# A change to a kernel

A Trainium2 kernel in raw Bass. Each change is traced through the code before it is run; then its result is given, and at the end why.

## The inputs

From the reference program:

~~~python
D_MODEL = 1024
BATCH = 1
SEQ = 256
DEPTH = 2
N_MIXERS = 4
D_FF = 2816
N_MOD = 9
EPS = 1e-6
Q_BLOCK = 128
GRID_W = 64
POOL_WINDOWS = (2, 4, 8, 16)
N_POOL = len(POOL_WINDOWS)
POOL_GROUP = D_MODEL // N_POOL
DIFF_HEADS = 8
DIFF_HEAD_DIM = D_MODEL // DIFF_HEADS // 2
DIFF_V_DIM = 2 * DIFF_HEAD_DIM
ROPE_THETA = 500000.0
ROT_DIM = DIFF_HEAD_DIM // 4
GQA_HEADS = 8
GQA_KV_HEADS = 2
GQA_HEAD_DIM = D_MODEL // GQA_HEADS
GQA_GROUP = GQA_HEADS // GQA_KV_HEADS
GQA_Q_DIM = GQA_HEADS * GQA_HEAD_DIM
GQA_KV_DIM = GQA_KV_HEADS * GQA_HEAD_DIM
AXIAL_THETA = 10000.0
AXIAL_DIM = GQA_HEAD_DIM // 2
CONV_WIDTH = 3
DEPTH_2 = 1
A_HEADS = 8
A_HEAD_DIM = 64
A_WIDTH = A_HEADS * A_HEAD_DIM
MOBA_BLOCK = 256
MOBA_TOPK = 3
MOBA_QCHUNK = 32
ROPE_THETA_2 = 10000.0
B_HEADS = 4
B_HEAD_DIM = 128
B_WIDTH = B_HEADS * B_HEAD_DIM
MLSTM_CHUNK = 64
CONV_WIDTH_2 = 4
D_FF_2 = ((8 * D_MODEL + 3 * 256 - 1) // (3 * 256)) * 256
NORM_EPS = 1e-6
IN_WIDTH = sum(IN_SIZES)
def setup_inputs(seed=0):
    out = dict(first_inputs(seed))
    for name, value in second_inputs(seed + 1).items():
        if name != "x":
            out[name + "_2"] = value
    return out
def setup_inputs(seed=0):
    import zlib
    import numpy as np
    out = dict(_drawn_inputs(seed))
    spreads = {}
    factors = {'norm_mix_g_2': 5.071,
     'b_igate_2': 200.0,
     'mlstm_norm_g_2': 23.625,
     'norm_ffn_g_2': 11.063,
     'norm_final_g_2': 21.585}
    for name, (base, spread) in spreads.items():
        noise = np.random.default_rng([zlib.crc32(name.encode()), seed]).standard_normal(out[name].shape)
        drawn = base * np.exp(spread * noise) if base else spread * noise
        out[name] = __import__('jax').numpy.asarray(drawn.astype(out[name].dtype))
    for name, factor in factors.items():
        out[name] = (out[name] * factor).astype(out[name].dtype)
    return out
~~~

## The kernel

This version passes the check below. Parts that the changes do not touch are left out, as marked.

~~~python
import math
from collections import namedtuple
from contextlib import ExitStack
import numpy as np
import concourse.bass as bass
from concourse import mybir
F32 = mybir.dt.float32
F32R = mybir.dt.float32r
ALU = mybir.AluOpType
ACT = mybir.ActivationFunctionType
AX = mybir.AxisListType
P = 128
D = 1024
S = 256
TB = S // P
KT = D // P
FF = 2816
EPS = 1e-6
# ... lines 19 to 26 left out
A, B, T, M = 4, 5, 6, 7
# ... lines 28 to 37 left out
    def __init__(self, first, i=None, per=0):
        self.first, self.i, self.per = first, i, per
        self.at = first if i is None else i * per + first
# ... lines 41 to 48 left out
    def next(self, name):
        n = self.n.get(name, 0)
        self.n[name] = n + 1
        if self.i is None:
            return Nth(n)
        return Nth(n, self.i, self.per[name])
    def seen(self, name):
        n = self.n.get(name, 0)
        return n if self.i is None else self.i * self.per[name] + n
# ... lines 58 to 99 left out
def build(nc, d, out):
    ctx = ExitStack()
    def sb(name, cols, dt=F32, parts=P):
        return ctx.enter_context(nc.sbuf_tensor(name, [parts, cols], dt))
    def sem(name):
        return ctx.enter_context(nc.semaphore(name))
    with ctx:
        ps = ctx.enter_context(nc.psum_tensor("ps", [P, 8, BLK], F32))
# ... lines 108 to 110 left out
        xres = sb("xres", TB * D)
        nthi = sb("nthi", KT * S, F32R)
        ntlo = sb("ntlo", KT * S, F32R)
        xn = sb("xn", TB * D)
        gate = sb("gate", D)
        hthi = sb("hthi", 2 * 2 * S, F32R)
        htlo = sb("htlo", 2 * 2 * S, F32R)
# ... lines 118 to 130 stand in the diff
        x = xres[:, :].rearrange("p (t n) -> p t n", t=TB)
        xnt = xn[:, :].rearrange("p (t n) -> p t n", t=TB)
        nth = nthi[:, :].rearrange("p (k s) -> p k s", k=KT)
# ... lines 134 to 141 stand in the diff
        def mod_cols(layer, v):
            at = (layer * NMOD + v) * KT
            return modc[:, at:at + KT]
# ... lines 145 to 154 left out
        def halves(buf, at):
# ... lines 156 to 159 left out
        prow = ar.take(P)
        brow = [ar.take(P, 72) for _ in range(2)]
        row = arena[:, 9984 - D:9984]
        ar = Arena()
        ar.at = 4 * MCH * 2 + MCH + TB * FFW
# ... lines 165 to 198 left out
        ar.at = rest
# ... lines 200 to 214 left out
        w_hi, w_lo, w_used = sem("w_hi"), sem("w_lo"), sem("w_used")
        filled = {b: sem(f"filled{b}") for b in (A, B, T, M)}
        xt_done, xn_dve, xn_act = sem("xt_done"), sem("xn_dve"), sem("xn_act")
        drained = {b: sem(f"drained{b}") for b in (A, B, T, M)}
# ... lines 219 to 224 left out
        first_landed = [[sem(f"first_landed{i}{h}") for h in range(2)] for i in range(4)]
        first_used = sem("first_used")
        c_landed, g_ready = sem("c_landed"), sem("g_ready")
# ... lines 228 to 233 stand in the diff
        row_landed, band_landed, attn_landed, mix_landed, late_landed = (
            sem("row_landed"), sem("band_landed"), sem("attn_landed"), sem("mix_landed"), sem("late_landed"))
        consts_set, cact_ready = sem("consts_set"), sem("cact_ready")
# ... lines 237 to 249 left out
        gated, gab_ready, pick_landed = sem("gated"), sem("gab_ready"), sem("pick_landed")
# ... lines 251 to 276 left out
        START = {"ffn0": 0, "pool": 33, "ffn1": 34, "ffn2": 67, "qkv": 100, "wo": 112, "ffn3": 116, "in": 149,
# ... lines 278 to 294 left out
        class Chain:
            def __init__(self, eng, s):
                self.eng, self.s, self.n = eng, s, 0
            def link(self, ins):
                ins.then_inc(self.s, 1)
                self.n += 1
            def wait(self):
                self.eng.wait_ge(self.s, self.n)
        def broadcast(row, n):
            return row.rearrange("(a n) -> a n", a=1).to_broadcast([P, n])
        @block.sync
        def _(sp):
# ... lines 307 to 313 left out
            def load_gu(w, j, k0, behind=()):
# ... lines 315 to 317 left out
                for s, count in behind:
                    sp.wait_ge(s, count)
                for g in range(2):
                    sp.dma_start(dst[:, :, g, :], src[:, k0:k0 + 4, g, bass.ds(j * FFW, FFW)]).then_inc(landed, 16)
# ... lines 322 to 360 left out
            sp.dma_start(cact[:, :], d["c_cols"]).then_inc(c_landed, 16)
            sp.dma_start(ident[:, :], d["ident"]).then_inc(ident_landed, 16)
            sp.dma_start(x, d["x"][0].rearrange("(t p) n -> p t n", p=P)).then_inc(x_landed, 16)
            sp.dma_start(prow[0:48, :], d["norm_g"].rearrange("l j (k p) -> (l j k) p", p=P)).then_inc(prm_landed, 16)
            sp.dma_start(prow[48:56, :], d["c"].rearrange("a (k p) -> (a k) p", p=P)).then_inc(prm_landed, 16)
            sp.dma_start(prow[56:64, :], d["norm_mix_g_2"].rearrange("a (k p) -> (a k) p", p=P)).then_inc(prm_landed, 16)
# ... lines 367 to 372 stand in the diff
            matrix(pool_pieces)
            ffn(1)
# ... lines 375 to 383 left out
            for t in range(TB):
                sp.wait_ge(y_ready, t + 1)
                sp.dma_start(out[0, t * P:(t + 1) * P, :], xnt[:, t, :]).then_inc(out_done, 16)
            sp.wait_ge(out_done, 16 * TB)
        @block.tensor
        def _(pe):
# ... lines 390 to 406 left out
            def columns(between=None):
                o = [None, None]
                for h in range(2):
# ... lines 410 to 416 left out
                    mm.then_inc(w_used, 1)
# ... lines 418 to 430 left out
                return mm
            def down_piece():
# ... lines 433 to 447 stand in the diff
                    for h in range(2):
# ... lines 449 to 457 stand in the diff
                        turned(1, h, first)
                        block_half(o, 1, h, w[b][h]).then_inc(w_used, 1)
                    if b == 0 and between:
                        between()
# ... lines 462 to 513 left out
            def turn_join(blocks=(0, 1)):
                for t in blocks:
                    j = n.next("join").at
                    if j < TB:
                        pe.wait_ge(rdiag_ready, j + 1)
                    for h in range(2):
                        if j >= TB:
                            pe.wait_ge(xs_ready, 2 * (j - TB) + h + 1)
                        for q in range(4):
                            o, c = ps[:, 2 * t + h, q * P:(q + 1) * P], slice((4 * h + q) * P, (4 * h + q + 1) * P)
                            if j >= TB:
                                mm = pe.transpose(o, xnt[:, t, c], ident[:, :])
                            else:
                                mm = pe.matmul(o, x[:, t, c], rdiag[:, t * P:(t + 1) * P], start=True, stop=True)
                        mm.then_inc(xt_done, 1)
# ... lines 529 to 613 left out
            def ffn_steps(f):
                def step(par, between=None, middle=None, behind=None):
# ... lines 616 to 621 left out
                    down_block(w, 1 - par, 1, False, False).then_inc(w_used, 1)
# ... lines 623 to 637 left out
            def ffn(f, gated):
# ... lines 639 to 655 left out
                d9 = down_piece()
# ... lines 657 to 661 left out
                if gated is not None:
                    gate_rows(gated, (B, M))
                d10 = down_piece()
                pe.wait_ge(drained[T], n.seen(T))
                down_block(d10, 0, 0, False, True).then_inc(sums_done, 1)
                down_block(d8, 0, 1, False, False).then_inc(w_used, 1)
                if MOD_LAST[f]:
                    sum_chunk()
# ... lines 670 to 681 stand in the diff
                o = [bank(A), bank(B), bank(T), ps[:, 1, :]]
                for t in range(TB):
                    for g in range(4):
# ... lines 685 to 712 left out
                mm.then_inc(w_used, 1)
# ... lines 714 to 870 left out
            def second_mix():
# ... lines 872 to 899 left out
                def turn_gates():
                    pe.wait_ge(gated, 1)
# ... lines 902 to 927 left out
                def first_convolved():
                    gate_products()
# ... lines 930 to 936 stand in the diff
                turn_conv(3, B)
                turn_gates()
# ... lines 939 to 1021 left out
                for c in range(2):
# ... lines 1023 to 1031 left out
                    mm.then_inc(w_used, 1)
# ... lines 1033 to 1036 left out
                for c in range(2):
# ... lines 1038 to 1045 left out
                    mm.then_inc(w_used, 1)
                pe.wait_ge(merged, 2)
                for t in range(TB):
                    for h in range(2):
                        turn_half(xnt, t, h)
                whole_onto_sums(n.next("turned").at)
# ... lines 1052 to 1058 stand in the diff
            pe.transpose(o[:, 128:200], brow[0][:, :], ident[0:72, 0:72])
            pe.transpose(o[:, 256:328], brow[1][:, :], ident[0:72, 0:72]).then_inc(filled[A], 1)
            pe.wait_ge(consts_set, 3)
            turn_row(gate[0:1, :])
            turn_join((0,))
            sum_chunk()
            turn_join((1,))
# ... lines 1066 to 1075 left out
        def _(act):
            n = Tally()
            own = Chain(act, act_chain)
            def make_hi():
                p = n.next("piece")
                act.wait_ge(raw_landed[p.first % RAW], p.lap(RAW) * 32 + 32)
                if p.i is not None or p.first >= RING:
                    act.wait_ge(w_used, p.back(RING - 2))
                s, r = p.first % RING, p.first % RAW
                nc.scalar.activation(whi[:, s * PIECE:(s + 1) * PIECE], raw[:, r * PIECE:(r + 1) * PIECE],
                                     ACT.Copy).then_inc(w_hi, 1)
            def split(k):
                for _ in range(k):
                    make_hi()
# ... lines 1090 to 1098 left out
            def full_at(b, p):
                n.next(b)
                act.wait_ge(w_used, p + 2)
                return ps[:, b, :]
            def full_with_piece(b, pieces_behind):
                n.next(b)
                act.wait_ge(w_used, n.seen("piece") - (pieces_behind - 1))
                return ps[:, b, :]
            def gated_half(j, o):
                nc.scalar.activation(sil[:, j, :], o[:, 0:FFW], ACT.Silu).then_inc(silu_done, 1)
# ... lines 1109 to 1111 left out
            def inner_hi(par):
                o = full(T)
                nc.scalar.activation(hthi[:, par * BLK:(par + 1) * BLK], o, ACT.Copy).then_inc(ht_hi, 1)
            def one_hi(par, t):
                o = full(T)
                nc.scalar.activation(hth[:, par, :, t * P:(t + 1) * P], o[:, 0:FFW].rearrange("p (k s) -> p k s", k=2), ACT.Copy)\
                  .then_inc(ht_hi, 1)
# ... lines 1119 to 1128 left out
            def gate_row(h, b, scale):
                o = full(b)
                nc.scalar.activation(gate[:, h * BLK:(h + 1) * BLK], o, ACT.Copy, scale=scale).then_inc(drained[b], 1)
            def squares(t):
                q = n.next("squares")
                act.wait_ge(x_ready, q.at + 1)
                junk = ps[:, 2 * t:2 * t + 2, :].rearrange("p b n -> p (b n)")
                nc.scalar.activation(junk, x[:, t, :], ACT.Square, accum_out=ss[:, t:t + 1]).then_inc(sq_done, 1)
            def second_half(t, j, g_cols, shift):
                act.wait_ge(xt_done, 4 * j + 2 * t + 2)
                if t == 0:
                    act.wait_ge(g_ready, j + 2)
                for q in range(4):
                    k = 4 + q
                    e = nc.scalar.activation(xnt[:, t, k * P:(k + 1) * P], ps[:, 2 * t + 1, q * P:(q + 1) * P],
                                             ACT.Identity, scale=g_cols[:, k:k + 1],
                                             bias=0.0 if shift is None else shift[:, k:k + 1])
                e.then_inc(xn_act, 1)
            def x_hi(t, j):
                for h in range(2):
                    act.wait_ge((xn_dve, xn_act)[h], 2 * j + t + 1)
# ... lines 1150 to 1191 stand in the diff
                gated_half(0, full(A))
                split(1)
                one_hi(0, 0)
                second_half(1, j, g_cols, shift)
                x_hi(1, j)
                gated_half(1, full(B))
                one_hi(1, 0)
# ... lines 1199 to 1206 left out
            def scaled_tiles(k0, j):
                act.wait_ge(g_ready, j)
                g_cols, shift = scol, mod_cols(0, 0)
# ... lines 1210 to 1213 left out
            def half_hi(t, h):
                act.wait_ge((xn_dve, xn_act)[t], h + 1)
                nc.scalar.activation(nth[:, 4 * h:4 * h + 4, t * P:(t + 1) * P],
                                     xnt[:, t, h * BLK:(h + 1) * BLK].rearrange("p (k s) -> p k s", k=4), ACT.Copy).then_inc(nt_hi, 1)
# ... lines 1218 to 1257 left out
            def turned_half_hi(t, h, b):
                o = full(b)
                nc.scalar.activation(nth[:, 4 * h:4 * h + 4, t * P:(t + 1) * P],
                                     o.rearrange("p (k s) -> p k s", k=4), ACT.Copy).then_inc(nt_hi, 1)
# ... lines 1262 to 1268 left out
            def keep_row(dst):
                o = full(M)
                nc.scalar.activation(dst, o[0:1, :], ACT.Copy).then_inc(drained[M], 1)
# ... lines 1272 to 1289 left out
            def ffn(f, j, cols_, gated):
# ... lines 1291 to 1294 left out
                ffn_steps(f)
                split(3)
                inner()
# ... lines 1298 to 1307 stand in the diff
                    act.wait_ge(shift_landed, 16)
                    act.wait_ge(pcols_ready, 1)
                    for k in range(KT):
                        nc.scalar.activation(mixed[:, k, :], mixed[:, k, :], ACT.Copy, scale=mod_cols(0, 3)[:, k:k + 1])\
                          .then_inc(shift_ready, 1)
                return START[f"ffn{f}"] + 29
            def scaled_band(t):
                act.wait_ge(rstd_done, TB + t + 1)
                nc.scalar.activation(band[:, 2:4, t, :], band[:, 2:4, t, :], ACT.Copy, scale=rstd[:, t:t + 1]).then_inc(band_s, 1)
            def pool():
# ... lines 1318 to 1327 left out
                row = n.next("gate")
                act.wait_ge(gate_used, 2 * row.at)
# ... lines 1330 to 1336 left out
            def diff_attention(j, g_cols, shift):
                def keep(b, t, o):
                    nc.scalar.activation(qkv[:, t, 0:BLK], o, ACT.Copy).then_inc(drained[A], 1)
                def block(b):
                    act.wait_ge(qkv_full, b + 1)
                    c0 = qkv_cols[b + 2]
                    nc.scalar.activation(qkv[:, 0, c0:c0 + BLK], ps[:, (b + 1) % 2, :], ACT.Copy).then_inc(qkv_read[0], 1)
                def turned_qk(h):
                    o = full(T)
                    nc.scalar.activation(qkT[:, h % 2, 0:S], o[:, 0:S], ACT.Copy, scale=HD1 ** -0.5)
                    nc.scalar.activation(qkT[:, h % 2, S:2 * S], o[:, S:2 * S], ACT.Copy).then_inc(drained[T], 1)
# ... lines 1348 to 1401 left out
                for t in range(TB):
                    act.wait_ge(early_turned, t + 1)
                    nc.scalar.activation(nth[:, 0:4, t * P:(t + 1) * P], ps[:, 2 * t + 1, :].rearrange("p (k s) -> p k s", k=4),
                                         ACT.Copy).then_inc(nt_hi, 1)
# ... lines 1406 to 1419 left out
                row = n.next("gate")
                act.wait_ge(gate_used, 2 * row.at)
# ... lines 1422 to 1427 left out
            def second_mix(j, g_cols):
                def keep(b, t, o):
# ... lines 1430 to 1435 stand in the diff
                def convolved(first, last):
                    for i in range(first, last):
# ... lines 1438 to 1440 left out
                def block(b, dst, func=ACT.Copy):
                    act.wait_ge(blk_full, b + 1)
                    nc.scalar.activation(dst, ps[:, (b + 1) % 2, :], func).then_inc(blk_read[0], 1)
                def others(b, dst, func=ACT.Copy):
                    act.wait_ge(w_used, START["in"] + 2 * b + 7)
# ... lines 1446 to 1457 left out
                own.wait()
                own.link(nc.scalar.activation(r0, r0, ACT.Exp, scale=-1.0))
                own.wait()
# ... lines 1461 to 1470 left out
                nc.scalar.activation(r1, r1, ACT.Exp, scale=-1.0).then_inc(rows_done, 1)
# ... lines 1472 to 1474 left out
                def decays(h):
                    pass_by(T, A)
                    act.wait_ge(decay_in, h + 1)
                    nc.scalar.activation(decay, decay, ACT.Exp, scale=-1.0).then_inc(decay_out, 1)
# ... lines 1479 to 1509 left out
                for h in range(HA + 1):
# ... lines 1511 to 1515 left out
                    if h:
# ... lines 1517 to 1520 left out
                        nc.scalar.activation(p[:, 0:P], ps[:, A, 0:P], ACT.Exp, bias=top[:, c:c + 1],
                                             accum_out=total[:, c:c + 1])
                        nc.scalar.activation(p[:, P:3 * P], ps[:, A, P:3 * P], ACT.Exp, bias=top[:, c + 1:c + 2],
                                             accum_out=total[:, c + 1:c + 2]).then_inc(drained[A], 1)
# ... lines 1525 to 1531 left out
                        nc.scalar.activation(paT, o[:, 0:3 * P], ACT.Copy).then_inc(drained[M], 1)
# ... lines 1533 to 1555 left out
            norm = scol, mod_cols(0, 0)
# ... lines 1557 to 1563 left out
            norm = scol, mod_cols(0, 6)
            j = join(*norm, (0, 0, 0, 1))
            at = ffn(1, j, norm, True)
            norm = scol, mod_cols(1, 0)
            j = join(*norm, (2, 1, 1, 0), tail=at)
            at = ffn(2, j, norm, True)
            norm = scol, mod_cols(1, 3)
            j = join(*norm, (2, 1, 1, 0), tail=at)
            diff_attention(j, *norm)
# ... lines 1573 to 1580 stand in the diff
            at = ffn(4, j, norm, False)
            squares(0)
            gated_half(1, full_at(B, at + 1))
            one_hi(0, 1)
            squares(1)
        @block.vector
        def _(dve):
# ... lines 1588 to 1597 left out
            def split(k):
                for _ in range(k):
                    make_lo()
# ... lines 1601 to 1609 left out
            def full_at(b, p):
                n.next(b)
                dve.wait_ge(w_used, p + 2)
                return ps[:, b, :]
# ... lines 1614 to 1647 left out
            def product(j, b):
                s = n.next("silu")
                dve.wait_ge(silu_done, s.at + 1)
                v.tensor_tensor(sil[:, j, :], sil[:, j, :], ps[:, b, FFW:2 * FFW], ALU.mult).then_inc(drained[b], 1)
# ... lines 1652 to 1662 left out
            def one_lo(par, t):
                n.next(T)
                dve.wait_ge(ht_hi, n.next("inner").at + 1)
                v.tensor_tensor(htl[:, par, :, t * P:(t + 1) * P], ps[:, T, 0:FFW].rearrange("p (k s) -> p k s", k=2),
                                hth[:, par, :, t * P:(t + 1) * P].bitcast(F32), ALU.subtract).then_inc(drained[T], 1)
# ... lines 1668 to 1798 left out
            def ffn(f, j, cols_, gated):
# ... lines 1800 to 1804 left out
                if f == 0:
                    norm_cols(norm_col(0, 1), mod_cols(0, 4))
                    v.engine_nop().then_inc(pcols_ready, 1)
# ... lines 1808 to 1811 left out
                c = MOD_NINTH[f] and add_chunk(halves=(0,))
                inner()
                split(1)
# ... lines 1815 to 1820 stand in the diff
                    keep_turned(chunk_at(*MOD_NINTH[f]))
                one_lo(0, 0)
                if MOD_LAST[f]:
                    add_chunk()
                if gated:
                    pass_by(M, B)
            def joined(t, last, gated=(M, B)):
                s = n.next(f"sums {t}")
                if t == 0:
                    dve.wait_ge(sums_done, s.at + 1)
                else:
                    dve.wait_ge(w_used, last + 2)
                o = ps[:, 2 * t:2 * t + 2, :].rearrange("p b n -> p (b n)")
                if gated:
                    if t == 0:
                        for b in gated:
                            dve.wait_ge(drained[b], n.seen(b))
                    v.tensor_tensor(xnt[:, t, :], o, gate[:, :], ALU.mult).then_inc(sums_read[t], 1)
                    dve.wait_ge(sums_read[t], s.at + 1)
                    v.engine_nop().then_inc(gate_used, 1)
                    v.tensor_tensor(x[:, t, :], x[:, t, :], xnt[:, t, :], ALU.add).then_inc(x_ready, 1)
                else:
                    v.tensor_tensor(x[:, t, :], x[:, t, :], o, ALU.add).then_inc(sums_read[t], 1)
# ... lines 1844 to 1857 stand in the diff
                own.wait()
            def first_half(t, j, g_cols, shift):
                dve.wait_ge(xt_done, 4 * j + 2 * t + 1)
                for k in range(4):
                    e = v.tensor_scalar(xnt[:, t, k * P:(k + 1) * P], ps[:, 2 * t, k * P:(k + 1) * P],
                                        g_cols[:, k:k + 1], None if shift is None else shift[:, k:k + 1],
                                        ALU.mult, *(() if shift is None else (ALU.add,)))
                e.then_inc(xn_dve, 1)
            def x_lo(t, halves=(0, 1)):
                for h in halves:
                    dve.wait_ge(nt_hi, n.next("turned half").at + 1)
                    at = nth[:, 4 * h:4 * h + 4, t * P:(t + 1) * P]
                    v.tensor_tensor(ntl[:, 4 * h:4 * h + 4, t * P:(t + 1) * P],
                                    xnt[:, t, h * BLK:(h + 1) * BLK].rearrange("p (k s) -> p k s", k=4),
                                    at.bitcast(F32), ALU.subtract).then_inc(nt_lo, 1)
            def pool_join(g_cols, shift, scale, last):
                j = n.next("join").at
                norm_cols(g_cols, scale)
                v.engine_nop().then_inc(g_ready, 1)
                joined(0, last, (M, M))
                joined(1, last, (M, M))
                dve.wait_ge(rstd_done, n.next("rstd").at + 1)
                n.next("rstd")
                split(1)
                first_half(0, j, scol[:, :], shift)
# ... lines 1883 to 1889 stand in the diff
                    g_cols = scol[:, :]
# ... lines 1891 to 1918 stand in the diff
                split(1)
                x_lo(1)
# ... lines 1921 to 1923 left out
                keep(1, 1, full_at(B, p + 3))
                split(1)
            def turned_half_lo(t, h, b):
# ... lines 1927 to 1932 left out
                v.engine_nop().then_inc(drained[b], 1)
# ... lines 1934 to 1937 left out
            def scaled_band(t):
                dve.wait_ge(rstd_done, n.next("rstd").at + 1)
                v.tensor_scalar(band[:, 0:2, t, :], band[:, 0:2, t, :], rstd[:, t:t + 1], None, ALU.mult).then_inc(band_v, 1)
            def mix(g):
# ... lines 1942 to 1944 left out
                for k in (2 * g, 2 * g + 1):
                    v.scalar_tensor_tensor(mixed[:, k, :], o[:, (k % 2) * S:(k % 2 + 1) * S], scol[:, k:k + 1], mixed[:, k, :],
                                           ALU.mult, ALU.add).then_inc(pool_mixed, 1)
                if g < 3:
                    dve.wait_ge(pool_mixed, 2 * g + 2)
                    v.engine_nop().then_inc(drained[(A, B, T)[g]], 1)
# ... lines 1951 to 2074 left out
            def second_mix(j, cols_):
                def keep(b, t, o):
                    v.tensor_copy(convin[:, b, t, :], o).then_inc(drained[B], 1)
                def others(b, dst):
                    dve.wait_ge(w_used, START["in"] + 2 * b + 7)
# ... lines 2080 to 2088 stand in the diff
                o = full(M)
                dve.wait_ge(mix_landed, 16 * 4)
# ... lines 2091 to 2096 stand in the diff
                own.wait()
                there = []
                for b in (T, A):
                    pass_by(b)
                    there.append((b, n.seen(b)))
                def convolve(first, last):
                    for i in range(first, last):
# ... lines 2104 to 2106 left out
                        for tap in range(4):
                            g = cols[:, C_CONV + 8 * tap + k:C_CONV + 8 * tap + k + 1]
                            src = pads[k][:, tap:tap + S]
                            if tap == 0:
                                own.link(v.tensor_scalar(qkc[:, k, :], src, g, None, ALU.mult))
                                own.wait()
                            elif tap < 3:
                                own.link(v.scalar_tensor_tensor(qkc[:, k, :], src, g, qkc[:, k, :], ALU.mult, ALU.add))
                                own.wait()
# ... lines 2116 to 2133 left out
                own.wait()
                own.link(v.tensor_tensor(r1, r1, r0, ALU.subtract))
                own.wait()
                own.link(v.tensor_tensor_scan(r2, ones[0:4, 0:1].to_broadcast([4, S]), r1, 0.0, ALU.mult, ALU.add))
                own.wait()
                own.link(v.tensor_tensor(r3, i_row, r2, ALU.subtract))
                own.wait()
                v.engine_nop().then_inc(drained[A], 1)
                own.link(v.tensor_tensor_scan(r0, r3, r3, 0.0, ALU.max, ALU.max))
                own.wait()
# ... lines 2144 to 2271 left out
                for c in range(2):
                    split(1)
                    sig = gab[:, :, c * BLK:(c + 1) * BLK]
                    for t, b in enumerate((A, B)):
# ... lines 2276 to 2280 left out
                        own.wait()
                        v.engine_nop().then_inc(drained[b], 1)
# ... lines 2283 to 2285 left out
                own.wait()
                for t in range(TB):
                    v.engine_nop().then_inc(merged, 1)
                turned_lo()
                split(2)
            v.engine_nop().then_inc(w_lo, 1)
            dve.wait_ge(x_landed, 16)
            for t in range(TB):
                v.engine_nop().then_inc(x_ready, 1)
# ... lines 2295 to 2299 left out
            v.tensor_copy(cols[:, :], o[:, 0:NROWS]).then_inc(cols_copied, 1)
            v.tensor_copy(modb[:, 0:72], o[:, 128:200]).then_inc(cols_copied, 1)
            v.tensor_copy(modb[:, 72:144], o[:, 256:328]).then_inc(cols_copied, 1)
            v.engine_nop().then_inc(drained[A], 1)
# ... lines 2304 to 2310 left out
            j, norm = n.next("join").at, (scol[:, :], mod_cols(0, 0))
            ffn(0, j, norm, True)
            pool()
            j, norm = pool_join(**normed(0, 2), last=START["ffn1"] - 1)
            ffn(1, j, norm, True)
            j, norm = join(**normed(1, 0), splits=(2, 1, 1), last=START["ffn2"] - 1, tail=True)
            ffn(2, j, norm, True)
            j, norm = join(**normed(1, 1), splits=(2, 1, 1), last=START["qkv"] - 1, tail=True)
# ... lines 2319 to 2325 stand in the diff
            for t in range(TB):
                joined(t, START["end"] - 1, None)
                if t == 0:
                    n.next(B)
                    product(1, B)
                    one_lo(0, 1)
                    dve.wait_ge(row_landed, 32)
                dve.wait_ge(rstd_done, n.next("rstd").at + 1)
# ... lines 2334 to 2336 left out
        def _(pool):
# ... lines 2338 to 2361 left out
            def load_chunks(f):
# ... lines 2363 to 2367 left out
                    load_loop(f)
                if MOD_NINTH[f]:
# ... lines 2370 to 2391 stand in the diff
                own.link(g.tensor_scalar(sums, sums, 1.0 / P, EPS, ALU.mult, ALU.add))
                own.wait()
                g.tensor_tensor(sums, sums, power[:, 0:1].to_broadcast([P, k]), ALU.pow).then_inc(heads_rstd, 1)
            def rope(x1, x2, cos, sin, tmp):
                own.wait()
                g.tensor_tensor(tmp[0], x1, cos, ALU.mult)
# ... lines 2398 to 2400 left out
                own.wait()
                g.tensor_tensor(x1, tmp[0], tmp[1], ALU.subtract)
                own.link(g.tensor_tensor(x2, tmp[2], tmp[3], ALU.add))
            def skip(k=1, **kw):
                for name, b in (("a", A), ("b", B), ("t", T), ("m", M)):
                    n.n[b] = n.n.get(b, 0) + kw.get(name, 0) * k
            def banks_of(f, gated=True):
# ... lines 2408 to 2415 stand in the diff
            g.memset(power[:, :], -0.5).then_inc(consts_set, 1)
            g.memset(ones[:, :], 1.0).then_inc(consts_set, 1)
            g.memset(small[:, :], 0.0).then_inc(consts_set, 1)
# ... lines 2419 to 2437 left out
            pool.dma_start(mixed.rearrange("p k s -> p (k s)"), broadcast(d["bsum"], KT * S)).then_inc(shift_landed, 16)
            load_chunk(*MOD_LAST[0], behind=1)
            pool.wait_ge(drained[M], n.seen(M) + 4)
            g.tensor_tensor(pcol, mod_cols(0, 5), cols[:, C_POOL:C_POOL + KT], ALU.mult).then_inc(pcol_ready, 1)
# ... lines 2442 to 2453 left out
            pool.dma_start(subln, broadcast(d["diff_subln_g"], P)).then_inc(attn_landed, 16)
            pool.dma_start(rope1.rearrange("p c t j -> p (c t j)"), d["rope1"]).then_inc(attn_landed, 16)
            pool.dma_start(lamrow, broadcast(d["diff_lambda"].rearrange("a j -> (a j)"), 256)).then_inc(attn_landed, 16)
# ... lines 2457 to 2467 left out
            def rope_heads(t, i0, i1, f):
# ... lines 2469 to 2474 left out
                own.wait()
# ... lines 2476 to 2496 left out
            skip(a=H1 + 1, b=H1 + 1, t=ATT_T, m=H1 + 1)
            join()
# ... lines 2499 to 2514 stand in the diff
            pool.wait_ge(mix_landed, 64)
            for i in range(2):
                for t in range(TB):
# ... lines 2518 to 2522 left out
                    own.wait()
                    pool_signal(roped)
            pool.wait_ge(conv_sum, 8)
            pool.dma_start(norm_b, broadcast(d["mlstm_norm_g_2"][0], 512)).then_inc(late_landed, 16)
# ... lines 2527 to 2530 left out
            pool.dma_start(row, broadcast(d["norm_final_g_2"], D)).then_inc(row_landed, 16)
# ... lines 2532 to 2545 left out
~~~

## The check

Each version is built for the chip and then run in the instruction-level simulator with its race detector on. The run must end, and the outputs must be finite and agree with the reference within bounds. A version can fail by a data race, a semaphore race, a deadlock, NaN or inf, wrong values, a read of memory that it has not written, or a refusal by the build. The simulator fills memory that was never written with NaN and refuses most reads of bytes that still belong to an earlier tile. The race detector takes semaphore waits and drains, with what follows from them, as order. Queue order serves between TensorE's matmuls and transposes, except in the row-tile case below; on another engine it does not order a compute instruction's write after an earlier compute instruction's read, whatever the distance. It also counts as data races, when nothing orders them, two engines on one PSUM bank and 32-partition quadrant, reads included; two matmuls from different row tiles of one tiling mode into one bank and quadrant; and two Pool instructions in which different Q7 cores both read or both write the same 16 partitions, the cores being counted from each operand's start partition. A wait on an engine's compute instruction covers its earlier compute instructions. Most reads of SBUF or PSUM bytes last written under another tensor's name are refused, padding included.

## Change 1, to the kernel above

~~~diff
--- before.py
+++ after.py
@@ -118,13 +118,15 @@
         arena = sb("arena", 9984)
         ident = sb("ident", P)
         ones = sb("ones", P)
-        cols = sb("cols", 112)
+        cols = sb("cols", 120)
         modb = sb("modb", 2 * NMOD * KT)
         modc = sb("modc", 2 * NMOD * KT)
         scol = sb("scol", KT)
         cact = sb("cact", KT)
         ss = sb("ss", 2)
+        ssg = sb("ssg", 2)
         rstd = sb("rstd", 2)
+        rboth = sb("rboth", 2)
         rdiag = sb("rdiag", TB * P)
         power = sb("power", 2)
         small = sb("small", 96)
@@ -134,8 +136,8 @@
         ntl = ntlo[:, :].rearrange("p (k s) -> p k s", k=KT)
         hth = hthi[:, :].rearrange("p (b k s) -> p b k s", b=2, k=2)
         htl = htlo[:, :].rearrange("p (b k s) -> p b k s", b=2, k=2)
-        C_NORM, C_C, C_MIX, C_FFN, C_CONV, C_POOL = 0, 48, 56, 64, 72, 104
-        NROWS = 112
+        C_NORM, C_C, C_MIX, C_FFN, C_CONV, C_POOL, C_FINAL = 0, 48, 56, 64, 72, 104, 112
+        NROWS = 120
         def norm_col(layer, j):
             at = C_NORM + (3 * layer + j) * KT
             return cols[:, at:at + KT]
@@ -228,6 +230,8 @@
         acc_step, acc_ready, acc_used, modc_ready = sem("acc_step"), sem("acc_ready"), sem("acc_used"), sem("modc_ready")
         gate_used, csum_done = sem("gate_used"), sem("csum_done")
         x_ready, x_step, sq_done, rstd_v, rstd_done = sem("x_ready"), sem("x_step"), sem("sq_done"), sem("rstd_v"), sem("rstd_done")
+        z_ready, zq_done, rboth_v, rboth_done = sem("z_ready"), sem("zq_done"), sem("rboth_v"), sem("rboth_done")
+        x_normed = sem("x_normed")
         rdiag_ready, xs_ready, nt_hi, nt_lo = sem("rdiag_ready"), sem("xs_ready"), sem("nt_hi"), sem("nt_lo")
         x_landed, prm_landed, ident_landed = sem("x_landed"), sem("prm_landed"), sem("ident_landed")
         cols_copied = sem("cols_copied")
@@ -367,6 +371,7 @@
             sp.dma_start(prow[64:72, :], d["norm_ffn_g_2"].rearrange("a (k p) -> (a k) p", p=P)).then_inc(prm_landed, 16)
             sp.dma_start(prow[72:104, :], d["conv_w_2"].rearrange("a j (k p) -> (a j k) p", p=P)).then_inc(prm_landed, 16)
             sp.dma_start(prow[104:112, :], d["pool_scale"].rearrange("(k p) -> k p", p=P)).then_inc(prm_landed, 16)
+            sp.dma_start(prow[112:120, :], d["final_g"].rearrange("(k p) -> k p", p=P)).then_inc(prm_landed, 16)
             for l in range(2):
                 sp.dma_start(brow[l], d["mod_b"][l, :].rearrange("(k p) -> k p", p=P)).then_inc(prm_landed, 16)
             ffn(0)
@@ -433,15 +438,15 @@
                 wh, wl = piece()
                 return (wh.rearrange("p (k h n) -> p k h n", k=2, h=2),
                         wl.rearrange("p (k h n) -> p k h n", k=2, h=2))
-            def down_block(w, par, t, start, stop):
+            def down_block(w, par, t, start, stop, halves=(0, 1)):
                 wh, wl = w
-                for h in range(2):
+                for h in halves:
                     for k in range(2):
                         mm = three(ps[:, 2 * t + h, :], hth[:, par, k, t * P:(t + 1) * P],
                                    htl[:, par, k, t * P:(t + 1) * P], wh[:, k, h, :], wl[:, k, h, :],
                                    start and k == 0, stop and k == 1)
                 return mm
-            def first_blocks(first, between=None):
+            def first_blocks(first, between=None, late=False):
                 w = [[], []]
                 for b in range(2):
                     o = bank((A, B)[b])
@@ -449,9 +454,10 @@
                         w[b].append(views())
                         turned(0, h, first)
                         mm = block_half(o, 0, h, w[b][h])
-                    mm.then_inc(filled[(A, B)[b]], 1)
-                    if b == 0:
-                        turn_join((1,))
+                        if h == 1:
+                            mm.then_inc(filled[(A, B)[b]], 1)
+                        if (b, h) == ((1, 0) if late else (0, 1)):
+                            turn_join((1,))
                 for b in range(2):
                     o = bank((A, B)[b])
                     for h in range(2):
@@ -670,12 +676,11 @@
                 o = bank(B)
                 for h in range(2):
                     block_half(o, 1, h, w[h]).then_inc(w_used, 1)
-                if f in (1, 2):
+                if f in (1, 2, 3):
                     turn_join((0,))
+                down_block(d9, 1, 1, False, False, halves=(0,))
                 turn_one(1, B)
-                down_block(d9, 1, 1, False, False).then_inc(w_used, 1)
-                if f == 3:
-                    turn_join((0,))
+                down_block(d9, 1, 1, False, False, halves=(1,)).then_inc(w_used, 1)
                 pe.wait_ge(drained[T], n.seen(T))
                 down_block(d10, 0, 1, False, True).then_inc(w_used, 1)
             def pool():
@@ -930,7 +935,7 @@
                     pe.wait_ge(drained[A], n.seen(A))
                     turn_conv(0, T)
                     turn_conv(1, A)
-                first_blocks(first, first_convolved)
+                first_blocks(first, first_convolved, late=True)
                 group(0, 0, 0)
                 pe.wait_ge(drained[B], n.seen(B))
                 turn_conv(2, T)
@@ -1052,7 +1057,7 @@
             pe.sem_inc(w_used, 1)
             pe.wait_ge(cact_ready, 1)
             own_chunk(0, 1)
-            pe.wait_ge(prm_landed, 16 * 8)
+            pe.wait_ge(prm_landed, 16 * 9)
             pe.wait_ge(ident_landed, 16)
             o = bank(A)
             pe.transpose(o[:, 0:NROWS], prow[0:NROWS, :], ident[0:NROWS, 0:NROWS])
@@ -1150,42 +1155,58 @@
                     nc.scalar.activation(nth[:, 4 * h:4 * h + 4, t * P:(t + 1) * P],
                                          xnt[:, t, h * BLK:(h + 1) * BLK].rearrange("p (k s) -> p k s", k=4),
                                          ACT.Copy).then_inc(nt_hi, 1)
-            def scaled_rows(t, times):
-                for _ in range(times):
-                    n.next("norms")
-                act.wait_ge(rstd_done, 2 * TB + n.seen("norms"))
+            def gained_squares(t):
+                act.wait_ge(sq_done, n.seen("squares"))
+                act.wait_ge(z_ready, t + 1)
+                junk = ps[:, 2 * t:2 * t + 2, :].rearrange("p b n -> p (b n)")
+                nc.scalar.activation(junk, xnt[:, t, :], ACT.Square, scale=D ** -0.5, accum_out=ssg[:, t:t + 1]).then_inc(zq_done, 1)
+            def scaled_rows(t, two_norms=False):
+                n.next("norms")
+                if two_norms:
+                    act.wait_ge(rboth_done, t + 1)
+                else:
+                    act.wait_ge(rstd_done, 2 * TB + n.seen("norms"))
+                r = rboth if two_norms else rstd
                 for h in range(2):
                     c = slice(h * BLK, (h + 1) * BLK)
-                    nc.scalar.activation(xnt[:, t, c], x[:, t, c], ACT.Copy, scale=rstd[:, t:t + 1]).then_inc(xs_ready, 1)
-            def join(g_cols, shift, splits, squared=1, tail=None):
+                    nc.scalar.activation(xnt[:, t, c], x[:, t, c], ACT.Copy, scale=r[:, t:t + 1]).then_inc(xs_ready, 1)
+            def join(g_cols, shift, splits, tail=None):
                 j = n.next("join").at
                 squares(0)
                 ahead = min(splits[0], 1)
                 split(ahead)
-                if squared == 2:
-                    split(splits[0] - ahead)
-                    squares(0)
-                scaled_rows(0, squared)
-                if squared == 1:
-                    split(splits[0] - ahead)
+                scaled_rows(0)
+                split(splits[0] - ahead)
                 if tail is not None:
                     gated_half(1, full_at(B, tail + 1))
-                if tail is not None and squared == 1:
                     second_half(0, j, g_cols, shift)
                     one_hi(0, 1)
                     x_hi(0, j)
                     split(splits[1])
                 else:
                     split(splits[1])
-                    if tail is not None and squared == 2:
-                        one_hi(0, 1)
                     second_half(0, j, g_cols, shift)
                     x_hi(0, j)
                 split(splits[2])
-                for _ in range(squared):
-                    squares(1)
+                squares(1)
                 split(splits[3])
-                scaled_rows(1, squared)
+                scaled_rows(1)
+                return j
+            def final_join(g_cols, tail):
+                j = n.next("join").at
+                squares(0)
+                gained_squares(0)
+                split(1)
+                scaled_rows(0, two_norms=True)
+                gated_half(1, full_at(B, tail + 1))
+                second_half(0, j, g_cols, None)
+                one_hi(0, 1)
+                x_hi(0, j)
+                split(2)
+                squares(1)
+                gained_squares(1)
+                scaled_rows(1, two_norms=True)
+                split(1)
                 return j
             def ffn_head(f, j, g_cols, shift):
                 p = START[f"ffn{f}"]
@@ -1298,10 +1319,13 @@
                 split(1)
                 inner_hi(1)
                 skip_chunk(MOD_NINTH[f])
+                if f == 3:
+                    split(1)
                 gated_half(0, full(A))
                 one_hi(0, 0)
                 if gated:
                     gate_rows(0.5, (B, M))
+                if f < 3:
                     split(1)
                 skip_chunk(MOD_LAST[f])
                 if f == 0:
@@ -1430,6 +1454,7 @@
                     nc.scalar.activation(convin[:, b, t, :], o, ACT.Copy).then_inc(drained[A], 1)
                 def pad(i, b):
                     o = full(b)
+                    act.wait_ge(x_normed, TB)
                     for e in range(2):
                         p = nc.scalar.activation(pads[2 * i + e][:, 3:259], o[:, 2 * e * P:2 * (e + 1) * P], ACT.Copy)
                     p.then_inc(drained[b], 1)
@@ -1573,8 +1598,8 @@
             norm = scol, mod_cols(1, 6)
             j = join(*norm, (2, 0, 1, 0))
             at = ffn(3, j, norm, True)
-            norm = cols[:, C_MIX:C_MIX + KT], None
-            j = join(*norm, (2, 1, 1, 0), squared=2, tail=at)
+            norm = scol, None
+            j = final_join(norm[0], at)
             second_mix(j, norm[0])
             norm = cols[:, C_FFN:C_FFN + KT], None
             j = join(*norm, (2, 0, 1, 0))
@@ -1815,6 +1840,8 @@
                 inner_lo(1)
                 if c:
                     add_chunk(halves=(1,), of=c)
+                if f == 3:
+                    split(1)
                 pass_by(A)
                 product(0, A)
                 if c:
@@ -1844,14 +1871,13 @@
                     dve.wait_ge(sums_read[t], s.at + 1)
                     v.engine_nop().then_inc(x_ready, 1)
                 n.next("x")
-            def normalized(t):
+            def gained(t):
                 dve.wait_ge(x_ready, n.seen("x"))
                 if t == 0:
                     dve.wait_ge(row_landed, 16)
-                dve.wait_ge(rstd_done, n.next("rstd").at + 1)
-                v.scalar_tensor_tensor(x[:, t, :], x[:, t, :], rstd[:, t:t + 1], row, ALU.mult, ALU.mult)\
-                 .then_inc(x_ready, 1)
-                n.next("x")
+                v.tensor_tensor(xnt[:, t, :], x[:, t, :], row, ALU.mult).then_inc(z_ready, 1)
+            def normalized(t):
+                v.scalar_tensor_tensor(x[:, t, :], x[:, t, :], rstd[:, t:t + 1], row, ALU.mult, ALU.mult).then_inc(x_normed, 1)
             def norm_cols(g_cols, scale):
                 dve.wait_ge(drained[M], n.seen(M))
                 own.link(v.scalar_tensor_tensor(scol[:, :], scale, 1.0, g_cols, ALU.add, ALU.mult))
@@ -1883,7 +1909,7 @@
                 x_lo(0)
                 split(3)
                 return j, (scol[:, :], shift)
-            def join(g_cols, shift, splits, last, gated=(M, B), scale=None, final=False, tail=False):
+            def join(g_cols, shift, splits, last, gated=(M, B), scale=None, tail=False):
                 j = n.next("join").at
                 if scale is not None:
                     norm_cols(g_cols, scale)
@@ -1891,28 +1917,39 @@
                 v.engine_nop().then_inc(g_ready, 1)
                 joined(0, last, gated)
                 split(splits[0])
-                if final:
-                    normalized(0)
-                    split(splits[1])
                 n.next("rstd")
                 if tail:
                     n.next(B)
                     product(1, B)
-                    if final:
-                        one_lo(0, 1)
                 first_half(0, j, g_cols, shift)
-                if tail and not final:
+                if tail:
                     one_lo(0, 1)
                 x_lo(0)
-                if not final:
-                    split(splits[1])
+                split(splits[1])
                 joined(1, last, gated)
-                if final:
-                    normalized(1)
-                    dve.wait_ge(rstd_done, n.seen("rstd") + 1)
                 split(splits[2])
                 n.next("rstd")
                 return j, (g_cols, shift)
+            def final_join(g_cols, last):
+                j = n.next("join").at
+                own.link(v.tensor_tensor(scol[:, :], g_cols, cols[:, C_FINAL:C_FINAL + KT], ALU.mult))
+                own.wait()
+                v.engine_nop().then_inc(g_ready, 1)
+                joined(0, last)
+                gained(0)
+                dve.wait_ge(rboth_done, 1)
+                split(1)
+                n.next("rstd")
+                n.next(B)
+                product(1, B)
+                first_half(0, j, scol[:, :], None)
+                one_lo(0, 1)
+                x_lo(0)
+                joined(1, last)
+                gained(1)
+                split(1)
+                n.next("rstd")
+                return j, (scol[:, :], None)
             def blocks_head(j, cols_, p, keep):
                 pass_by(A)
                 first_half(1, j, *cols_)
@@ -2080,9 +2117,12 @@
                     v.tensor_copy(dst, ps[:, 2 + (b + 1) % 2, :]).then_inc(blk_read[1], 1)
                 p = START["in"]
                 pass_by(A)
+                dve.wait_ge(rstd_done, n.seen("rstd"))
+                split(1)
                 first_half(1, j, *cols_)
-                split(1)
                 x_lo(1)
+                normalized(0)
+                normalized(1)
                 keep(1, 0, full(B))
                 split(3)
                 n.next(A)
@@ -2091,6 +2131,7 @@
                 v.tensor_tensor(gz, o[:, 0:16].rearrange("p (t g) -> p t g", t=TB),
                                 gbias.unsqueeze(1).to_broadcast([P, TB, 8]), ALU.add).then_inc(gated, 1)
                 v.engine_nop().then_inc(drained[M], 1)
+                dve.wait_ge(x_normed, TB)
                 for q in pads:
                     v.memset(q[:, 0:3], 0.0)
                 own.link(v.memset(vbx[:, :, :, P:P + 1], 1.0))
@@ -2319,7 +2360,7 @@
             diff_attention(j, norm)
             j, norm = join(**normed(1, 2), splits=(1, 1, 0), last=START["ffn3"] - 1, gated=(M, T))
             ffn(3, j, norm, True)
-            j, norm = join(cols[:, C_MIX:C_MIX + KT], None, splits=(1, 1, 1), last=START["in"] - 1, final=True, tail=True)
+            j, norm = final_join(cols[:, C_MIX:C_MIX + KT], START["in"] - 1)
             second_mix(j, norm)
             j, norm = join(cols[:, C_FFN:C_FFN + KT], None, splits=(1, 1, 0), last=START["ffn4"] - 1, gated=None)
             ffn(4, j, norm, False)
@@ -2370,22 +2411,28 @@
                     load_chunk(*MOD_NINTH[f])
                 if MOD_LAST[f]:
                     load_chunk(*MOD_LAST[f])
-            def rms_of(t, times=1, turn=True):
-                for _ in range(times):
-                    r = n.next("rstd").at
-                    pool.wait_ge(sq_done, r + 1)
-                    g.tensor_scalar(ss[:, t:t + 1], ss[:, t:t + 1], 1.0 / D, EPS, ALU.mult, ALU.add)\
-                     .then_inc(rstd_v, 1)
-                    pool.wait_ge(rstd_v, r + 1)
-                    g.tensor_tensor(rstd[:, t:t + 1], ss[:, t:t + 1], power[:, 0:1], ALU.pow)\
-                     .then_inc(rstd_done, 1)
+            def rms_of(t, turn=True, two_norms=False):
+                r = n.next("rstd").at
+                pool.wait_ge(sq_done, r + 1)
+                g.tensor_scalar(ss[:, t:t + 1], ss[:, t:t + 1], 1.0 / D, EPS, ALU.mult, ALU.add)\
+                 .then_inc(rstd_v, 1)
+                pool.wait_ge(rstd_v, r + 1)
+                if two_norms:
+                    pool.wait_ge(zq_done, t + 1)
+                    g.tensor_scalar(ssg[:, t:t + 1], ss[:, t:t + 1], EPS, ssg[:, t:t + 1], ALU.mult, ALU.add)\
+                     .then_inc(rboth_v, 1)
+                    pool.wait_ge(rboth_v, t + 1)
+                    g.tensor_tensor(rboth[:, t:t + 1], ssg[:, t:t + 1], power[:, 0:1], ALU.pow)\
+                     .then_inc(rboth_done, 1)
+                g.tensor_tensor(rstd[:, t:t + 1], ss[:, t:t + 1], power[:, 0:1], ALU.pow)\
+                 .then_inc(rstd_done, 1)
                 if turn:
                     pool.wait_ge(rstd_done, r + 1)
                     g.tensor_scalar(rdiag[:, t * P:(t + 1) * P], ident[:, :], rstd[:, t:t + 1], None, ALU.mult)\
                      .then_inc(rdiag_ready, 1)
-            def rms(times=1, turn=True):
+            def rms(turn=True, two_norms=False):
                 for t in range(TB):
-                    rms_of(t, times, turn)
+                    rms_of(t, turn, two_norms)
             def pool_signal(s):
                 g.engine_nop().then_inc(s, 1)
             def head_rms(sums, k):
@@ -2408,8 +2455,8 @@
                 skip(a=11, b=11 + gated - (f == 0), t=14 - (f == 0),
                      m=2 * (f == 0) + len(MOD_STEP[f]) + sum(bool(m[f]) for m in (MOD_HEAD, MOD_TURN, MOD_NINTH, MOD_LAST)) + (2 * TURNS if MOD_LOOP[f] else 0)
                      + gated)
-            def join(times=1):
-                rms(times, turn=False)
+            def join(two_norms=False):
+                rms(turn=False, two_norms=two_norms)
             for h in range(2):
                 for j in (2, 0):
                     load_own_chunk(*MOD_FIRST[j], j, halves=(h,))
@@ -2499,16 +2546,16 @@
             pool.wait_ge(nt_lo, 20)
             load_chunks(3)
             banks_of(3)
-            pool.wait_ge(drained[M], n.seen(M))
+            pool.wait_ge(drained[M], n.seen(M) - 1)
+            pool.dma_start(row, broadcast(d["final_g"], D)).then_inc(row_landed, 16)
             pool.dma_start(mask_q, d["mask_q"]).then_inc(mask_landed, 16)
             pool.dma_start(mask_k, d["mask_k"]).then_inc(mask_landed, 16)
-            pool.dma_start(row, broadcast(d["final_g"], D)).then_inc(row_landed, 16)
             pool.dma_start(w8, d["w_in_2"][0].rearrange("(k p) n -> p k n", p=P)[:, :, GATE_COL:GATE_COL + 8])\
                 .then_inc(mix_landed, 16)
             pool.dma_start(gbias[:, 0:4], broadcast(d["b_igate_2"][0], 4)).then_inc(mix_landed, 16)
             pool.dma_start(gbias[:, 4:8], broadcast(d["b_fgate_2"][0], 4)).then_inc(mix_landed, 16)
             pool.dma_start(rope2.rearrange("p c t j -> p (c t j)"), d["rope2"]).then_inc(mix_landed, 16)
-            join(2)
+            join(two_norms=True)
             skip(b=3)
             pool.wait_ge(drained[B], n.seen(B))
             pool.dma_start(pick, d["pick"]).then_inc(pick_landed, 16)
~~~

### Trace

1. The hunks in order.
   - SBUF: `cols` 112→120, new `ssg` and `rboth`, `C_FINAL`=112, `NROWS`=120.
   - Semaphores: `z_ready`, `zq_done`, `rboth_v`, `rboth_done`, `x_normed`.
   - SP: a ninth parameter DMA into `prow[112:120]`.
   - PE: `halves` in `down_block`; `late` in `first_blocks`; in the ffn tail d9 is split around `turn_one`, and `turn_join((0,))` for f=3 comes earlier; the `prm_landed` wait becomes 144.
   - ACT: `gained_squares`, `scaled_rows`, `final_join`; the f=3 split moves ahead of `gated_half(0)`; `pad` waits on `x_normed`.
   - DVE: an extra f=3 split; `gained`, `normalized`, `final_join`; a reordered `second_mix` head; a wait before the pad memsets.
   - Pool: `rms_of` with two norms, the `row` DMA first, and the `drained[M]` wait lowered by one.

2. Parameter rows. Six gain DMAs and two `brow` DMAs gave 8; `final_g` makes 9, and PE waits for 16*9. `prow` has 128 partitions by `ar.take(P)`, judging by its 104:112 use. The transpose writes columns 0..119 and the next starts at 128, so there is no overlap. `cols[:, 112:120]` is copied by `o[:, 0:NROWS]`. The declared sizes grow by 8+2+2 words, 48 bytes per partition.

3. Algebra. With ms = mean(x²), r = (ms+eps)^-½ and z = x·final_g, the second statistic is r²·mean(z²)+eps. The product of both rstds is (mean(z²)+eps·(ms+eps))^-½. ACT squares z·D^-½, so `ssg` is mean(z²). Pool forms `ss`·EPS+`ssg` from the already adjusted `ss`, then pow -½. `scol` = mix gain × final gain. The transposed product equals the old double normalization.

4. Pool ordering. The `ssg` update follows waits on `rstd_v` r+1 and `zq_done` t+1; `rboth` follows `rboth_v` t+1. All operands are SBUF, same partitions. The rstd pow follows and reads `ss[:, t]`. Could ACT overwrite `ss[:, t]` first? Its next write is at the following join, after an `x_ready` from DVE, which by then has passed `dve.wait_ge(rstd_done, n.seen("rstd"))`. That closes it.

5. `xnt` and the junk banks. `joined(0)` writes `xnt[:,0]`, adds into x and signals `x_ready`; `gained(0)` waits for that count, overwrites `xnt[:,0]` and signals `z_ready` 1. ACT reads it after `z_ready` 1, and writes junk to banks 0 and 1 after `sq_done`, so its own earlier junk write is ordered. `scaled_rows` overwrites `xnt[:,0]` after `rboth_done` 1, which follows `zq_done` 1. PE writes banks 0,1 only after `xs_ready`. The t=1 trip is the same with counts 2 and banks 2,3.

6. Counts. The old final join raised `x_ready` four times and ran four squares and four rstds; now each is two. ACT's `squares` tally, Pool's `rstd` tally, DVE's two `n.next("rstd")` and ACT's two `norms` all fall together. `xs_ready` still gets 4, so PE's `2 * (j - TB) + h + 1` holds.

7. Late `normalized`. Could it write x while ACT still reads `x[:,1,512:1024]` in `scaled_rows(1)`? `first_half(1)` waits only for xt_done 4j+3, which does not cover h=1. But `x_lo(1)` then waits for both nt_hi counts; ACT issues those after `second_half(1)`, later than `scaled_rows(1)`, and a wait on an engine's compute instruction covers its earlier compute instructions. Row 0's rstd is covered by the rstd wait. The later x reader is DVE after its own `x_normed` wait.

8. Overlays on `row`. `pad` on ACT and the memsets on DVE wait for `x_normed` 2. DVE signals it before `keep(1, 0, full(B))`, needing no pad, so no cycle. Where `convin` lies is left out. The final-gain DMA into `row` follows `conv_sum` 8, hence the pads, hence `normalized`.

9. The earlier Pool wait. `drained[M]` at seen−1 lets `row`, masks, `w8` and `rope2` load before the last M drain, which with no closing chunk is ACT's gate row into `gate`, a separate tensor. The inputs of the PE gate product and `MOD_LAST[3]` are left out; the printed lines show no conflict.

10. Piece counts. ACT's final join was 2+1+1=4 and is 1+2+1=4; f=3 still has its one split. DVE was 3 in the join and is 2 plus one in ffn. PE's late `turn_join((1,))` needs three pieces; before `first_half(1)` DVE has made 1+1+1, then a fourth. The fourth hi comes in `split(2)`, before `squares(1)`. No cycle there.

11. Does the moved f=3 split wait on a release that needs `one_hi(0, 0)`? Its piece is START+33, needing w_used START+35−RING. `full_at(B, tail+1)` waits for START+32, reached after both late block halves, so before d8's release w_used is START+29. Six ring slots satisfy this; five would ask for START+30, which comes after d10's block and therefore after `one_hi(0, 0)`. The value of RING is left out. The older f=2 order shows only that RING is at least 5: piece START+35 is made before `gated_half(1)`. The question stays open, with no printed line producing the hang.

12. PE tail. `turn_join((0,))` at f=3 needs `xs_ready` from `scaled_rows(0)`, which ACT issues before `gated_half(1)`, on which `turn_one(1, B)` depends. d9's h=0 half goes to bank 2, accumulating with start False and reading `hth` par 1. The w_used increment stays on the last half. In `first_blocks`, filled[A] is still raised before the default join, and with `late` the join falls between B's two halves, with B signalled after h=1.

13. Weighing. No fault follows from the printed lines. The riskiest new access is `normalized` writing x late, closed by `x_lo(1)`'s nt_hi waits; the residual risks are the ring depth behind the moved split and the left-out arena overlays. The forecast is a pass.

Verdict before the run: it passes the check (chance of passing: 73 in 100).

### Result

The version passed the check. It also gave the right result on a Trainium2 chip.

## Why change 1 passed

A near version failed with a data race:

~~~text
RaceCondition: Single-core race (core 0)
READ(xres) without proper synchronization with prior op WRITE(xres) which is DVE instruction #860, but this READ is only synchronized with DVE instructions through #858.
Prior Instruction I-9694 : DVE TensorTensor out=[dt.float32@xres_set:[[2048, 128], [1, 1024]]] in=[dt.float32@xres_set:[[2048, 128], [1, 1024]], dt.float32@xn_set:[[2048, 128], [1, 1024]]] op=AluOpType.add  update:S[x_ready]++1
Current Instruction I-9696 : DVE TensorTensor wait:S[row_landed]>=16 out=[dt.float32@xn_set:[[2048, 128], [1, 1024]]] in=[dt.float32@xres_set:[[2048, 128], [1, 1024]], dt.float32@arena_set+8960:[[9984, 128], [1, 1024]]] op=AluOpType.mult  update:S[z_ready]++1
~~~

From that version to this one (the hunks that bear on the fault; 6 others are left out):

~~~diff
--- before.py
+++ after.py
@@ -1870,9 +1873,10 @@
                 n.next("x")
             def gained(t):
+                dve.wait_ge(x_ready, n.seen("x"))
                 if t == 0:
                     dve.wait_ge(row_landed, 16)
                 v.tensor_tensor(xnt[:, t, :], x[:, t, :], row, ALU.mult).then_inc(z_ready, 1)
             def normalized(t):
-                v.scalar_tensor_tensor(x[:, t, :], x[:, t, :], rstd[:, t:t + 1], row, ALU.mult, ALU.mult)
+                v.scalar_tensor_tensor(x[:, t, :], x[:, t, :], rstd[:, t:t + 1], row, ALU.mult, ALU.mult).then_inc(x_normed, 1)
             def norm_cols(g_cols, scale):
                 dve.wait_ge(drained[M], n.seen(M))
~~~

The easiest break is in DVE's own back-to-back work on `x`. `joined(t, ...)` ends its gated branch with `v.tensor_tensor(x[:, t, :], ..., ALU.add).then_inc(x_ready, 1)`, and `gained(t)` reads the same row next. `dve.wait_ge(x_ready, n.seen("x"))` at the head of `gained` orders the two.

The near version lacked that line. Its message names the pair: I-9694, the add writing `xres`, raises `x_ready`. I-9696, the multiply into `xn`, waits only for `row_landed` and is synchronized only through DVE #858, while the write is #860. `row_landed` comes from a DMA and says nothing about the add. Before change 1, `normalized` carried the same `x_ready` wait.

The rule comes from the message and the Trainium skill's VectorE page: queue order and the DRAIN do not make a same-engine read-after-write safe.

The late overwrite of `x` also holds. `x_lo(1)` waits for `nt_hi` increments that ACT issues after `scaled_rows(1)`, and `dve.wait_ge(rstd_done, n.seen("rstd"))` covers both rstd columns.

The printed hunk also adds the `x_normed` increment to `normalized`, and six other hunks are left out. The message names none of these, and no run shown here isolates them.

The trace in hindsight. Step 5 decided it: it names the `x_ready` wait in `gained`, exactly the line the near version lacked. Steps 4 and 7 close the other main risks, `ss`/`rstd` and the late write of `x`. The recounts agree: 144 for `prm_landed`, 4j+3 for `xt_done`, two instead of four `x_ready`, ACT pieces 4 and 4, `w_used` START+32 for `full_at`.

Step 11 left the value of `RING` open; the pass shows that the moved split does not hang in this build. Step 8 rested on unprinted arena overlays, and step 9 on `MOD_LAST[3]` and the gate product's inputs. The pass shows no race there in the simulator, but it does not reveal those lines.

To carry over. When a change inserts a VectorE instruction that reads what the preceding VectorE instruction wrote, check that an explicit drain or a wait from which that write's completion follows stands between them, such as a wait on the write's own semaphore count; here the wait on a DMA's semaphore, `row_landed`, does not order the pair.
